# A change to a kernel

A Trainium2 kernel in Tile. Each change is traced through the code before it is run; then its result is given, and at the end why.

## The inputs

From the reference program:

~~~python
D_MODEL = 1024
BATCH = 1
SEQ = 1024
DEPTH = 1
HEAD_DIM = 64
SWA_Q_HEADS = 8
SWA_KV_HEADS = 2
SWA_GROUP = SWA_Q_HEADS // SWA_KV_HEADS
WINDOW = 128
FOX_HEADS = 4
MLA_HEADS = 4
MLA_Q_RANK = 256
MLA_KV_RANK = 128
MLA_NOPE_DIM = 64
MLA_ROPE_DIM = 32
MLA_V_DIM = 64
ROPE_THETA = 10000.0
REL_BUCKETS = 32
REL_MAX_DIST = 128
D_FF = 2816
CONV_WIDTH = 3
Q_BLOCK = 128
EPS = 1e-6
NEG_INF = -1e30
SWA_WIDTH = SWA_Q_HEADS * HEAD_DIM
FOX_WIDTH = FOX_HEADS * HEAD_DIM
MLA_WIDTH = MLA_HEADS * MLA_V_DIM
MIX_WIDTH = SWA_WIDTH + FOX_WIDTH + MLA_WIDTH
SWA_COLS = (SWA_Q_HEADS + 2 * SWA_KV_HEADS) * HEAD_DIM
FOX_COLS = 3 * FOX_HEADS * HEAD_DIM + FOX_HEADS
MLA_COLS = MLA_Q_RANK + MLA_KV_RANK + MLA_ROPE_DIM
IN_COLS = SWA_COLS + FOX_COLS + MLA_COLS
MLA_QK_DIM = MLA_NOPE_DIM + MLA_ROPE_DIM
kernel_name = "hymba_swa_fox_mla_convffn_trunk"
_drawn_inputs = setup_inputs
def setup_inputs(seed: int = 0) -> dict:
    key = jax.random.key(seed)
    ks = jax.random.split(key, 20)
    L, D = DEPTH, D_MODEL
    f32 = jnp.float32
    def nrm(k, shape, scale):
        return jax.random.normal(k, shape, f32) * scale
    def gain(k, shape):
        return 1.0 + 0.05 * jax.random.normal(k, shape, f32)
    return {
        "x": jax.random.normal(ks[0], (BATCH, SEQ, D), f32),
        "attn_pre_norm": gain(ks[1], (L, D)),
        "w_in": nrm(ks[2], (L, D, IN_COLS), D ** -0.5),
        "forget_bias": 2.0 + 0.5 * jax.random.normal(ks[3], (L, FOX_HEADS), f32),
        "swa_sinks": nrm(ks[4], (L, SWA_Q_HEADS), 0.5),
        "rel_bias": nrm(ks[5], (REL_BUCKETS, SWA_Q_HEADS), 0.5),
        "q_latent_norm": gain(ks[6], (L, MLA_Q_RANK)),
        "w_uq": nrm(ks[7], (L, MLA_Q_RANK, MLA_HEADS * MLA_QK_DIM), MLA_Q_RANK ** -0.5),
        "kv_latent_norm": gain(ks[8], (L, MLA_KV_RANK)),
        "w_ukv": nrm(ks[9], (L, MLA_KV_RANK, MLA_HEADS * (MLA_NOPE_DIM + MLA_V_DIM)), MLA_KV_RANK ** -0.5),
        "group_norm": gain(ks[10], (L, MIX_WIDTH)),
        "w_out": nrm(ks[11], (L, MIX_WIDTH, D), MIX_WIDTH ** -0.5),
        "attn_post_norm": gain(ks[12], (L, D)),
        "ffn_pre_norm": gain(ks[13], (L, D)),
        "w_up": nrm(ks[14], (L, D, 2 * D_FF), D ** -0.5),
        "conv_w": nrm(ks[15], (L, CONV_WIDTH, 2 * D_FF), CONV_WIDTH ** -0.5),
        "conv_b": nrm(ks[16], (L, 2 * D_FF), 0.02),
        "w_down": nrm(ks[17], (L, D_FF, D), D_FF ** -0.5),
        "ffn_post_norm": gain(ks[18], (L, D)),
    }
def setup_inputs(seed=0):
    import zlib
    import numpy as np
    out = dict(_drawn_inputs(seed))
    spreads = {}
    factors = {'swa_sinks': 8.0, 'q_latent_norm': 2.715, 'conv_b': 3.423}
    for name, (base, spread) in spreads.items():
        noise = np.random.default_rng([zlib.crc32(name.encode()), seed]).standard_normal(out[name].shape)
        drawn = base * np.exp(spread * noise) if base else spread * noise
        out[name] = __import__('jax').numpy.asarray(drawn.astype(out[name].dtype))
    for name, factor in factors.items():
        out[name] = (out[name] * factor).astype(out[name].dtype)
    return out
~~~

## The kernel

This version passes the check below. Parts that the changes do not touch are left out, as marked.

~~~python
from contextlib import ExitStack
import numpy as np
import concourse.bass as bass
import concourse.tile as tile
from concourse import mybir
from concourse._compat import with_exitstack
F32 = mybir.dt.float32
F32R = mybir.dt.float32r
BF16 = mybir.dt.bfloat16
AF = mybir.ActivationFunctionType
ALU = mybir.AluOpType
AX = mybir.AxisListType
PSUM = bass.MemoryType.PSUM
DRAM = bass.MemoryType.DRAM
P = 128
SEQ = 1024
D = 1024
NT = SEQ // P
NK = D // P
DFF = 2816
NC2 = DFF // P
EPS = 1e-6
NEG = -1e30
FORDER = ("K1a K1b Q1a Q1b rope CAa CAb CKa CKb Csq CBa CBb Qsq Css Crb k0 k1 Qss v0 v1 v2 v3 KAa Qrb KAb q0 q1 q2 q3 "
          "VAa VAb A2a SV A1a A1b A0a A0b A3a A3b MB A2b")
NFILL = (1, 3, 5)
# ... lines 27 to 33 stand in the diff
ENG = {"cth": "V", "ctl": "G", "uph": "V", "upl": "V", "dnh": "A", "dnl": "G", "tgh": "V", "tgl": "V", "woh": "A",
# ... lines 35 to 66 stand in the diff
    V, A, G, T = nc.vector, nc.scalar, nc.gpsimd, nc.tensor
    cst = ctx.enter_context(tc.tile_pool(name="cst", bufs=1))
    slots = ctx.enter_context(tc.tile_pool(name="slots", bufs=SLOTS))
    small = ctx.enter_context(tc.tile_pool(name="small", bufs=6))
    dram = ctx.enter_context(tc.tile_pool(name="dram", bufs=1, space=DRAM))
    ps2 = ctx.enter_context(tc.tile_pool(name="ps2", bufs=2, space=PSUM))
    ps1 = ctx.enter_context(tc.tile_pool(name="ps1", bufs=2, space=PSUM))
    def E(k):
        return {"A": A, "V": V, "G": G}[ENG[k]]
    def scale_by(dst, src, s, eng):
        if eng is A:
            A.mul(dst, src, s)
        else:
            eng.tensor_scalar(out=dst, in0=src, scalar1=s, scalar2=None, op0=ALU.mult)
    def S(name, dt=F32, shape=(P, 1024), tag="s", bufs=None):
        return slots.tile(list(shape), dt, tag=tag, name=name, bufs=bufs)
    def sm(name, w, dt=F32):
        return small.tile([P, w], dt, tag=f"sm{w}", name=name)
    def bank(name, tag="mm", shape=(P, 512)):
        tag = TAGS.get(name, tag)
        return (ps2 if tag == "sc" else ps1).tile(list(shape), F32, tag=tag, name=name)
    def banks(name, shape=(P, 1024)):
        return ps2.tile(list(shape), F32, tag="sc", name=name)
    def load(dst, src):
        dst = dst.bitcast(F32) if dst.dtype == F32R else dst
        src = src.bitcast(F32) if src.dtype == F32R else src
        nc.sync.dma_start(out=dst, in_=src)
    def const(name, shape, src, dt=F32):
# ... lines 95 to 97 left out
    def blk(i, n=P):
        return slice(i * n, (i + 1) * n)
    def rstd(dst, ssq, n):
        w = ssq.shape[-1]
        v = sm("var", w)
        V.tensor_scalar(out=v, in0=ssq, scalar1=1.0 / n, scalar2=EPS, op0=ALU.mult, op1=ALU.add)
        G.tensor_tensor(out=dst, in0=v, in1=mhalf[:, 0:w], op=ALU.pow)
    def square_sum(dst, src):
        for c in range(dst.shape[-1]):
            s = src[:, blk(c, 512)] if dst.shape[-1] > 1 else src
            j = small.tile([P, 512], BF16, tag="junk", name="junk", bufs=1)
            A.activation(j[:, 0:s.shape[-1]], s, AF.Square, accum_out=dst[:, c:c + 1])
# ... lines 110 to 115 left out
        V.tensor_tensor(out=dst, in0=h[:, :, 0], in1=h[:, :, 1], op=ALU.add)
    def copy_hi(dst, src, eng):
        if eng is V:
            V.tensor_copy(dst, src)
        else:
            A.copy(dst, src)
    def sub(dst, x, hi, eng=None):
        (eng or G).tensor_tensor(out=dst, in0=x, in1=hi.bitcast(F32), op=ALU.subtract)
    def mm3(ps, lh, ll, rh, rl, start, stop):
        T.matmul(ps, lhsT=lh, rhs=rh, start=start, stop=False)
        T.matmul(ps, lhsT=lh, rhs=rl, start=False, stop=False)
        T.matmul(ps, lhsT=ll, rhs=rh, start=False, stop=stop)
    KF0, QF0, CKV, CQ, KF1, QF1, KA, VA, QA = 0, 1, 2, 3, 5, 6, 7, 8, 9
    TG = 292
    wkeys = []
    ctile = {"K1": KF1, "Q1": QF1, "CK": CKV, "CA": CQ, "CB": CQ + 1, "KA": KA, "VA": VA}
    ctile.update({f"A{j}": QA + j for j in range(4)})
    for i in (KF0, QF0):
        wkeys.append((("ct", i), a["wqk"][i], 1024))
    for j in range(4):
        wkeys.append((("tg", j), a["wtg"][j], 2 * TG))
    forder = FORDER.split()
    for s in forder:
        if s[:2] in ctile and s[2] == "a":
            wkeys.append((("ct", ctile[s[:2]]), a["wqk"][ctile[s[:2]]], 1024))
        elif s == "k0":
            wkeys.append((("ukv", 0), a["w_ukv"], 512))
        elif s == "q0":
# ... lines 144 to 153 stand in the diff
    def w_ahead(ld, sp):
        while wpos[0] < min(ld, len(wkeys)):
            key, src, n = wkeys[wpos[0]]
            wpos[0] += 1
            wraw[key] = S("wraw")
            load(wraw[key][:, 0:n], src)
        while wpos[1] < min(sp, len(wkeys)):
            key, src, n = wkeys[wpos[1]]
            wpos[1] += 1
            raw = wraw.pop(key)[:, 0:n]
            hi, lo = S("wh", F32R), S("wl", F32R)
            if key[0] == "wo":
                scale_by(raw, raw, g_grp[:, key[1]:key[1] + 1], E("wog"))
            e = key[0] if key[0] in ("up", "dn", "tg", "wo") else "ct"
            copy_hi(hi[:, 0:n], raw, E(e + "h"))
            sub(lo[:, 0:n], raw, hi[:, 0:n], E(e + "l"))
            wsp[key] = (hi, lo)
    def W(key, ld=LD, sp=SP):
        j = windex[key]
        w_ahead(j + ld, j + sp)
        return wsp[key]
    pp = const("pp", [P, 27], a["pp"])
    g_pre, g_ql, g_kvl, g_grp, g_ffn = (pp[:, 0:8], pp[:, 8:10], pp[:, 10:11], pp[:, 11:19], pp[:, 19:27])
    mhalf = cst.tile([P, 8], F32, name="mhalf")
    V.memset(mhalf, -0.5)
    warm = cst.tile([P, 8], F32, name="warm")
# ... lines 180 to 187 stand in the diff
    hTh = [S(f"hTh{k}", F32R) for k in range(NK)]
    hTl = [S(f"hTl{k}", F32R) for k in range(NK)]
    R = S("R")
    def xT_load(c, k, n):
        raw = S("xTraw", F32, (P, 2, 512))
        load(raw[:, 0:n], a["xT"][:, k:k + n, blk(c, 512)])
        return [raw[:, j] for j in range(n)]
    def xT_split(c, k, raw):
        cs = blk(c, 512)
        A.activation(hTh[k][:, cs], raw, AF.Identity, scale=g_pre[:, k:k + 1])
        V.scalar_tensor_tensor(out=hTl[k][:, cs], in0=raw, scalar=g_pre[:, k:k + 1], in1=hTh[k][:, cs].bitcast(F32),
                               op0=ALU.mult, op1=ALU.subtract)
    def x_load(c):
        xts = [S("xt") for tt in range(4)]
        for tt in range(4):
# ... lines 203 to 211 left out
        ps = bank("bps", "tp")
        for tt in range(4):
# ... lines 214 to 217 left out
    def ct_mm(ps, i, c):
        wh, wl = W(("ct", i))
        cs = blk(c, 512)
# ... lines 221 to 223 left out
    def ct_evac(ps, i, c):
        if c == 0:
            ctmp[i] = S(f"ct{i}")
        if i in (QF0, QF1) or i >= QA:
            V.scalar_tensor_tensor(out=ctmp[i][:, blk(c, 512)], in0=ps, scalar=0.125, in1=R[:, blk(c, 512)],
                                   op0=ALU.mult, op1=ALU.mult)
        else:
            V.tensor_tensor(out=ctmp[i][:, blk(c, 512)], in0=ps, in1=R[:, blk(c, 512)], op=ALU.mult)
        if c == 1 and i not in (VA, CKV, CQ, CQ + 1):
            load(cd[i], ctmp[i])
    cd = dram.tile([13, P, SEQ], F32, name="cd")
    vfd = dram.tile([NT, P, 256], F32, name="vfd")
    mvd = dram.tile([NT, P, 256], F32, name="mvd")
    mqd = dram.tile([4, P, SEQ], F32, name="mqd")
    mkd = dram.tile([2, P, SEQ], F32, name="mkd")
    krd = dram.tile([64, SEQ], F32, name="krd")
    fqd = dram.tile([4, 4, SEQ], F32, name="fqd")
    fkd = dram.tile([4, 4, SEQ], F32, name="fkd")
# ... lines 242 to 247 stand in the diff
    for j in range(2):
        wsp[wkeys[j][0]] = w0[j][1:]
    wpos[0] = wpos[1] = 2
    def w0_load(j, c):
        load(w0[j][0][:, blk(c, 512)], wkeys[j][1][:, blk(c, 512)])
    def w0_split(j, c):
        raw, hi, lo = [w[:, blk(c, 512)] for w in w0[j]]
        copy_hi(hi, raw, V)
        sub(lo, raw, hi)
    w0_load(0, 0)
    raws = xT_load(0, 0, 1)
    w0_load(1, 0)
    raws += xT_load(0, 1, 1) + xT_load(0, 2, 2)
# ... lines 261 to 266 left out
    fb, sink = vecs[:, 0:4], vecs[:, 4:12]
# ... lines 268 to 271 left out
    with tc.manual_schedule(engines={A.engine, V.engine, G.engine}):
        for c in range(2):
            for k in range(NK):
# ... lines 275 to 279 left out
                for j, ps in enumerate((pk, pq)):
                    _, wh, wl = w0[j]
# ... lines 282 to 285 left out
    def tg_mm(ps, t):
        w = [W(("tg", j), 1, 1) for j in range(4)]
        for k in range(NK):
            wh, wl = w[k // 2]
            cs = blk(k % 2, TG)
# ... lines 291 to 294 left out
        ps = bank("pstg")
# ... lines 296 to 299 left out
        V.tensor_tensor(out=Z[:, :, t], in0=vt[:, 256:260], in1=fb, op=ALU.add)
# ... lines 301 to 317 left out
    def bias_line():
        rb = sm("rb", 8)
# ... lines 320 to 323 left out
        load(ml[0:8, 0:384], a["mline"])
        ps = bank("bps", "tp")
        T.matmul(ps[0:8, 0:384], lhsT=rb[0:32], rhs=ol[0:32, 0:384], start=True, stop=True)
        V.tensor_tensor(out=ml[0:8, 0:384], in0=ps[0:8, 0:384], in1=ml[0:8, 0:384], op=ALU.add)
# ... lines 328 to 334 stand in the diff
    identb = const("identb", [P, P], a["identb"], BF16)
    maskb = const("maskb", [P, P], a["maskb"], BF16)
    nsink = cst.tile([P, 8], F32, name="nsink")
    tc.keep_in_program_order(V.tensor_scalar(out=nsink, in0=sink, scalar1=-1.0, scalar2=None, op0=ALU.mult))
# ... lines 339 to 342 left out
    def forget():
        z = Z.rearrange("p h t -> p (h t)")
        e = sm("fe", 32)
        V.scalar_tensor_tensor(out=e, in0=z, scalar=-1.0, in1=z, op0=ALU.mult, op1=ALU.min)
        A.activation(e, e, AF.Exp)
        A.activation(e, e, AF.Ln, bias=ones[:, 0:1])
        lf = sm("flf", 32)
        V.scalar_tensor_tensor(out=lf, in0=z, scalar=0.0, in1=e, op0=ALU.min, op1=ALU.subtract)
# ... lines 351 to 356 left out
        ps = bank("fps", "tp")
# ... lines 358 to 367 left out
    def rope_k():
        cs = S("ropecs")
# ... lines 370 to 373 left out
        tmp = S("krt")
        t1, t2 = kr[:, :, 0:16], kr[:, :, 16:32]
# ... lines 376 to 382 left out
        for c in range(2):
            tp = bank("tpk", "tp")
# ... lines 385 to 391 left out
    def lat_split(j, c):
        cs = blk(c, 512)
# ... lines 394 to 397 left out
        V.scalar_tensor_tensor(out=lat[j][1][:, cs], in0=ctmp[j][:, cs], scalar=g, in1=lat[j][0][:, cs].bitcast(F32),
                               op0=ALU.mult, op1=ALU.subtract)
    def lat_sq(js):
        sq = [S("lsq") for j in js]
# ... lines 402 to 406 left out
    def lat_ssq(js):
        x = 0 if js[0] == CKV else 1
        sq = lat["sq", js[0]]
        ps = bank("psl", "tp")
# ... lines 411 to 415 left out
    def lat_rb(x):
# ... lines 417 to 419 left out
        for c in range(2):
            cs = blk(c, 512)
# ... lines 422 to 434 left out
    def mla_v(t2):
        wh, wl = W(("ukv", 0))
        ps = bank("psmv")
# ... lines 438 to 441 left out
        for j in range(2):
            A.mul(vt[:, j], ps[:, blk(j, 256)], rlat[:, 0, 2 * t2 + j:2 * t2 + j + 1])
        load(mvd[2 * t2:2 * t2 + 2].rearrange("j p c -> p j c"), vt)
    def mla_q(h):
        wh, wl = W(("uq", 0))
        qt = S("mqt")
        for c in range(2):
            ps = bank("psmq")
            for j in range(2):
                ws = slice(j * 512 + h * P, j * 512 + (h + 1) * P)
                mm3(ps, wh[:, ws], wl[:, ws], lat[CQ + j][0][:, blk(c, 512)], lat[CQ + j][1][:, blk(c, 512)], j == 0, j == 1)
            V.tensor_tensor(out=qt[:, blk(c, 512)], in0=ps, in1=rbl[1][:, blk(c, 512)], op=ALU.mult)
        load(mqd[h], qt)
    def dup(src, name):
        t = S(name)
# ... lines 457 to 467 stand in the diff
        if h % 2 == 0:
            vr = S("vr", F32, (P, NT, P))
            load(vr, src[:, :, 64 * h:64 * h + 128].rearrange("t p c -> p t c"))
            for e in range(2):
                v = S("v", F32R, (P, NT, P))
                es = blk(e, 64)
                copy_hi(v[:, :, 0:64], vr[:, :, es], E("vh"))
                sub(v[:, :, 64:128], vr[:, :, es], v[:, :, 0:64], E("vl"))
                vals[key, h + e] = v
        return vals[key, h]
    def fox_prep(h):
        rows = blk(h % 2, 64)
        el = E(f"fl{h}")
        kraw = dup(cd[(KF0, KF1)[h // 2], rows, :], "fkr")
        qraw = dup(cd[(QF0, QF1)[h // 2], rows, :], "fqr")
        kk, kl = S("fk", F32R), S("fkl", F32R)
# ... lines 484 to 491 left out
        heads["f", h] = dict(passes=[(q2, 128, kk), (qf, 68, kl)], v=values("f", h, vfd),
                             k=h // 2, e=h % 2, d=8 + h)
    def mla_prep(h):
# ... lines 495 to 499 left out
        copy_hi(kh, kraw, E("mk"))
        sub(kl, kraw, kh, E("ml"))
        qh, ql = S("mqh", F32R), S("mql", F32R)
        copy_hi(qh, qraw, E("mq"))
        sub(ql, qraw, qh, E("ml"))
        heads["m", h] = dict(passes=[(qh, 128, kh), (ql, 128, kh), (qh, 128, kl)], v=values("m", h, mvd),
# ... lines 506 to 514 stand in the diff
        return pt
    def add_halves(dst, src, e):
        es, xs = blk(e, 64), blk(1 - e, 64)
        t = small.tile([P, 256], F32, tag="ot", name="ot", bufs=2)
        tv = t if len(src.shape) == 2 else t.rearrange("p (a b) -> p a b", b=P)
        copy_hi(tv[es], src[xs], E("ah"))
        V.tensor_tensor(out=dst[es], in0=src[es], in1=tv[es], op=ALU.add)
    def dense_A(hd, pr):
        passes = hd["passes"]
        res = []
        sc = None
        for ii in range(2):
            i = 2 * pr + ii
# ... lines 528 to 533 left out
            elif n == 640:
                off = 128
            c0 = 0
            while c0 < n:
                c1 = min(n, (off + c0) // 512 * 512 + 512 - off)
                for x, (ql, rows, kl) in enumerate(passes):
                    T.matmul(sc[:, off + c0:off + c1], lhsT=ql[0:rows, blk(i)], rhs=kl[0:rows, c0:c1],
                             start=x == 0, stop=x == len(passes) - 1)
                    if c1 == n and x == 0:
                        T.matmul(sc[:, off + n - P:off + n], lhsT=identb, rhs=maskb, start=False, stop=False)
                c0 = c1
            s = sc[:, off:off + n]
# ... lines 546 to 552 stand in the diff
    def dense_B(hd, pr, pp_):
        acc = bank("accd")
        for jp in range(pr + 1):
            tp = bank("tpd", "tp")
            d = int(jp == pr)
            for jj in range(2):
                j = 2 * jp + jj
                for ii in range(2):
# ... lines 561 to 572 stand in the diff
    bias = [None, None]
    def make_bias():
        base = bd[0:1, 0:1]
        for g in range(2):
            bias[g] = S(f"bias{g}", F32, (P, 4, 256))
            load(bias[g], bass.AP(tensor=base.tensor, offset=base.offset + 4 * g * 384 + 127,
                                  ap=[[8 * 384 - 1, P], [384, 4], [1, 256]]))
    va = []
    def swa_values():
        va.extend(S(f"va{g}", F32R, (P, NT, P)) for g in range(2))
        for c in range(2):
            tp = bank("tpv", "tp", (P, 4, P))
            for tt in range(4):
                T.transpose(tp[:, tt], ctmp[VA][:, blk(4 * c + tt)], ident)
            for g in range(2):
                ts_ = blk(c, 4)
                src = tp[:, :, blk(g, 64)]
# ... lines 590 to 592 left out
    def swa_keys():
        for g in range(2):
            raw = dup(cd[KA, blk(g, 64), :], "skr")
            kk, kl = S("sk", F32R), S("skl", F32R)
# ... lines 597 to 601 left out
    def swa_q(n):
        raw = S("sqr", F32, (P, 8, P))
        src = cd[QA:QA + 4].rearrange("j (e r) c -> r (j e) c", e=2)[:, :, blk(n)]
        load(raw[0:64], src)
        load(raw[64:128], src)
        q = S("sq", F32R, (P, 8, P))
        copy_hi(q, raw, E("sq"))
        for g in range(2):
            rows, cols = blk(1 - g, 64), blk(g, 4)
            sub(q[rows, cols], raw[rows, cols], q[rows, cols], E("sql"))
        swq[n] = q
    def swa_A(n, g):
        kk, kl = swk[g]
        q = swq[n]
        sc = banks("scs", (P, 4, 256))
        k0 = 0 if n else 128
        ks = slice((n - 1) * P + k0, (n + 1) * P)
# ... lines 619 to 625 stand in the diff
        V.tensor_reduce(out=mx, in_=p[:, :, k0:], axis=AX.X, op=ALU.max, negate=True)
        V.tensor_tensor(out=nm, in0=mx, in1=nsink[:, gs], op=ALU.min)
        V.tensor_tensor(out=es, in0=sink[:, gs], in1=nm, op=ALU.add)
        A.activation(es, es, AF.Exp)
        for h in range(4):
            A.activation(p[:, h, k0:], p[:, h, k0:], AF.Exp, bias=nm[:, h:h + 1],
                         accum_out=den[:, n, 4 * g + h:4 * g + h + 1])
        V.tensor_tensor(out=den[:, n, gs], in0=den[:, n, gs], in1=es, op=ALU.add)
        return p
    def swa_B(n, g, p, oA):
        acc = bank("accs", "mm", (P, 4, P))
        ws = (0, 1) if n else (1,)
        for w in ws:
            tp = bank("tps", "tp")
            for h in range(4):
# ... lines 641 to 647 stand in the diff
    rga = cst.tile([P, NT], F32, name="rga")
    def mixed1(t, part, oA=None):
        on = S("on", F32, (P, 512))
        hs = blk(part, 8)
        rd = sm("rden", 8)
        V.reciprocal(rd, den[:, t, hs])
        tp = bank("tpo", "tp")
        for j in range(4):
            T.transpose(tp[:, blk(j)], oA[:, j] if part == 0 else oBC[t // 2][:, j, blk(t % 2)], ident)
        V.tensor_tensor(out=on.rearrange("p (h c) -> p h c", c=64), in0=tp.rearrange("p (h c) -> p h c", c=64),
                        in1=rd.rearrange("p (h o) -> p h o", o=1).broadcast_to([P, 8, 64]), op=ALU.mult)
        gs = (slice(0, 512),) if part == 0 else (slice(0, 256), slice(256, 512))
        sq = sm("gsq", len(gs))
        for j, g in enumerate(gs):
# ... lines 662 to 671 left out
    def mixed2(t, part):
        on = tokT[t, part]
        o = S("ohl", F32R, (P, 2, 4, P))
        tp = bank("tpo2", "tp")
# ... lines 676 to 685 left out
    def out_proj(t, part):
        wo = [W(("wo", 4 * part + k), 1, 1) for k in range(4)]
        o = tokT[t, part]
        first = t not in zt
# ... lines 690 to 692 left out
        for hf in range(2):
            hs = blk(hf, 512)
# ... lines 695 to 701 left out
            elif first:
                copy_hi(z[:, hs], ps, E("z"))
            else:
                V.tensor_tensor(out=z[:, hs], in0=ps, in1=z[:, hs], op=ALU.add)
    def post(t):
        z = zt.pop(t)
        xt = xr.pop(t)
        sq, r = sm("zsq", 1), sm("zr", 1)
        square_sum2(sq, [z])
        rstd(r, sq, D)
        V.scalar_tensor_tensor(out=z, in0=z, scalar=r, in1=env["gpost"], op0=ALU.mult, op1=ALU.mult)
        (V if t >= NT - 2 else E("pa")).tensor_tensor(out=z, in0=z, in1=xt, op=ALU.add)
        load(x2d[blk(t), :], z)
        sq2, r2 = sm("zsq", 1), sm("zr", 1)
        square_sum2(sq2, [z])
# ... lines 717 to 773 stand in the diff
        ct_evac(ps, i, c)
        if CKV <= i < KF1:
            lat_split(i, c)
    fsteps = {"rope": (0.9, rope_k), "Csq": (0, step(lat_sq, (CKV,))), "Css": (1.7, step(lat_ssq, (CKV,))),
              "Qsq": (0, step(lat_sq, (CQ, CQ + 1))), "Qss": (1.7, step(lat_ssq, (CQ, CQ + 1))),
              "Crb": (1.2, step(lat_rb, 0)), "Qrb": (1.2, step(lat_rb, 1)), "SV": (0.9, swa_values),
              "MB": (0.1, make_bias)}
    for j in range(4):
        fsteps[f"v{j}"] = (0.7, step(mla_v, j))
        fsteps[f"q{j}"] = (2.6, step(mla_q, j))
        fsteps[f"k{j}"] = (1.3, step(mla_k, j))
    for s, i in ctile.items():
# ... lines 786 to 801 left out
    for key, prep in (("f", fox_prep), ("m", mla_prep)):
# ... lines 803 to 828 left out
    def get_gpost():
        env["gpost"] = S("gpost")
        load(env["gpost"], a["post"][0:1, :].broadcast_to([P, D]))
    def swa_b(n, g):
        if n not in oA:
            oA[n] = S("oA", F32, (P, 4, P))
        swa_B(n, g, P_.pop((n, g)), oA[n])
    def swa_a(n, g):
        P_[n, g] = swa_A(n, g)
    last = units[-NL:]
# ... lines 839 to 844 stand in the diff
        steps[f"U{j}"] = step(unit, *last[j])
    per = {"Q": swa_q, "A0": lambda n: swa_a(n, 0), "A1": lambda n: swa_a(n, 1), "B0": lambda n: swa_b(n, 0),
           "B1": lambda n: swa_b(n, 1), "M10": lambda n: mixed1(n, 0, oA.pop(n)), "M11": lambda n: mixed1(n, 1),
           "M20": lambda n: mixed2(n, 0), "M21": lambda n: mixed2(n, 1), "O1": lambda n: out_proj(n, 1),
           "O0": lambda n: out_proj(n, 0), "P": post, "X": x_again}
    seq = [(at, f) for s, at in ABS.items() for f in [steps[s]]]
    for s, at in REL.items():
        seq += [(n + at, step(per[s], n)) for n in range(1 if s == "Q" else 0, NT)]
    seq.sort(key=lambda x: x[0])
    for j, (key, h, pr) in enumerate(units[:-NL]):
        if pr == PH[j // 4]:
            prep_next()
        unit(key, h, pr)
        budget[0] += RH[j // 4] * (1.2 + 1.3 * pr)
        if budget[0] > 0:
            run_fill(cost=budget)
# ... lines 861 to 913 stand in the diff
    c["triu"] = np.triu(np.ones((P, P), np.float32))
    import ml_dtypes
    c["identb"] = np.eye(P, dtype=np.float32).astype(ml_dtypes.bfloat16)
    c["maskb"] = np.where(np.arange(P)[None, :] > np.arange(P)[:, None], NEG, 0.0).astype(ml_dtypes.bfloat16)
# ... lines 918 to 942 left out
def layouts(i):
# ... lines 944 to 961 left out
    cw = np.concatenate([f["conv_w"][0], f["conv_b"]], axis=0)
# ... lines 963 to 983 left out
~~~

## The check

Each version is built for the chip and then run in the instruction-level simulator with its race detector on. The run must end, and the outputs must be finite and agree with the reference within bounds. A version can fail by a data race, a semaphore race, a deadlock, NaN or inf, wrong values, a read of memory that it has not written, or a refusal by the build. The simulator fills memory that was never written with NaN and refuses most reads of bytes that still belong to an earlier tile. Tile gives a tile its slot at its first write; tiles of one tag take their slots in the order in which the code first writes them, while other ready work may be reordered; a deadlock over slots is found when the kernel is built. The race detector takes semaphore waits and drains, with what follows from them, as order. Queue order serves between TensorE's matmuls and transposes, except in the row-tile case below; on another engine it does not order a compute instruction's write after an earlier compute instruction's read, whatever the distance. It also counts as data races, when nothing orders them, two engines on one PSUM bank and 32-partition quadrant, reads included; two matmuls from different row tiles of one tiling mode into one bank and quadrant; and two Pool instructions in which different Q7 cores both read or both write the same 16 partitions, the cores being counted from each operand's start partition. A wait on an engine's compute instruction covers its earlier compute instructions. Most reads of SBUF or PSUM bytes last written under another tensor's name are refused, padding included.

## Change 1, to the kernel above

~~~diff
--- before.py
+++ after.py
@@ -27,7 +27,7 @@
 RH = (1.002, 1.147, 1.241, 1.2, 1.96, 0.699)
 PH = (1, 2, 2, 0, 1, 2)
 LD, SP = 4, 2
-SLOTS = 43
+SLOTS = 41
 TAGS = {"tpd": "tp", "tps": "tp", "accd": "mm", "accs": "mm", "tpo": "sc", "tpo2": "tp", "tph": "tp", "pso": "mm",
         "psl": "tp", "bps": "tp", "psct": "mm", "psmk": "mm", "psmv": "tp", "psmq": "mm", "tpv": "tp", "bps2": "tp",
         "tpk": "tp"}
@@ -35,32 +35,22 @@
        "wol": "G", "wog": "G", "fk": "V", "fq": "A", "fl0": "G", "fl1": "G", "fl2": "G", "fl3": "G", "mk": "A",
        "mq": "V", "ml": "G", "vh": "V", "vl": "V", "pth": "A", "ah": "A", "sk": "V", "skl": "G", "sq": "V",
        "sql": "G", "m2": "A", "z": "A", "pm": "V", "pa": "G", "guh": "A", "m1": "G", "lat": "A", "kc": "V"}
-NF = 4
+NF = 6
 NL = 8
-GROUPS = (3,) * 6 + (4,)
-PRE = (0, NC2, 1, NC2 + 1, 2)[:NF]
+CHUNKS = (2, 3, 3)
+NS = sum(CHUNKS)
+GROUPS = ((16, 17, 18), (19, 20, 21))
+PRE = (0, NC2, 1, NC2 + 1, 2, NC2 + 2)[:NF]
+NP = NF // 2
+PB = 6
 ABS = {"PN": -3.91, "U0": -3.427, "keys": -7.788, "w0": -4.979, "U1": -3.23, "w1": -3.623, "U2": -2.305,
        "w2": -2.806, "gpost": -2.965, "U3": -1.233, "w3": -0.594, "q0": -1.659, "w4": 0.013, "w5": 1.081,
        "w6": 1.144, "w7": 1.978, "U4": -1.137, "U5": -0.206, "U6": 0.041, "U7": 0.919, "DB": 1.772, "H00": 7.856,
        "F00": 10.308, "H01": 8.644, "F01": 10.708, "H02": 8.81, "F02": 11.089, "H03": 8.98, "F03": 11.447,
        "H10": 11.264, "H11": 11.311, "H12": 11.375, "H13": 11.394, "F10": 11.547, "F11": 11.631, "F12": 11.969,
-       "F13": 12.11}
+       "F13": 12.11, "T0": 11.41, "T1": 11.42, "F04": 11.5, "F05": 11.52, "F14": 12.2, "F15": 12.3}
 REL = {"Q": -0.965, "A0": 0.595, "A1": 0.092, "M10": 2.221, "B0": 1.243, "M11": 0.739, "O1": 2.446, "B1": 1.525,
        "M20": 2.627, "M21": 1.902, "O0": 2.761, "P": 3.706, "X": 1.747}
-def fsteps2():
-    s = []
-    i0 = 0
-    for n in GROUPS:
-        i1 = i0 + n
-        for i in range(i0 + 1, i1):
-            s += [("up", (i,)), ("up", (NC2 + i,))]
-        if i1 < NC2:
-            s.append(("up", (i1,)))
-        s.append(("dn", tuple(range(i0, i1))))
-        if i1 < NC2:
-            s.append(("up", (NC2 + i1,)))
-        i0 = i1
-    return s
 @with_exitstack
 def trunk_kernel(ctx: ExitStack, tc: tile.TileContext, a: dict, out: bass.AP):
     nc = tc.nc
@@ -144,10 +134,8 @@
             wkeys.append((("uq", 0), a["w_uq"], 1024))
     for k in (4, 5, 6, 7, 0, 1, 2, 3):
         wkeys.append((("wo", k), a["w_out"][k], 1024))
-    wkeys.append((("up", 0), a["w_up"][0], 1024))
-    wkeys.append((("up", NC2), a["w_up"][NC2], 1024))
-    for key, i in fsteps2():
-        wkeys += [((key, j), a["w_up" if key == "up" else "w_down"][j], 1024) for j in i]
+    for i in PRE:
+        wkeys.append((("up", i), a["w_up"][i], 1024))
     windex = {k[0]: j for j, k in enumerate(wkeys)}
     wraw, wsp = {}, {}
     wpos = [0, 0]
@@ -180,8 +168,6 @@
     A.copy(warm, mhalf)
     ones = cst.tile([P, P], F32, name="ones")
     V.memset(ones, 1.0)
-    ptb = [cst.tile([P, 2, 5 * P], F32R, name=f"pt{j}") for j in range(2)]
-    npt = [0]
     rst = cst.tile([P, NT], F32, name="rst")
     den = cst.tile([P, NT, 16], F32, name="den")
     ident = cst.tile([P, P], F32, name="ident")
@@ -242,6 +228,7 @@
     bd0 = dram.tile([8, 384], F32, name="bd0")
     bd = dram.tile([P, 8 * 384], F32, name="bd")
     x2d = dram.tile([SEQ, D], F32, name="x2d")
+    gd = dram.tile([NC2, P, SEQ], F32, name="gd")
     def step(f, *x):
         return lambda: f(*x)
     w0 = [(S("wraw"), S("wh", F32R), S("wl", F32R)) for j in range(2)]
@@ -328,7 +315,7 @@
         load(bd0, ml[0:8, 0:384])
         flat = bd0.rearrange("h u -> (h u)").rearrange("(o n) -> o n", o=1)
         for j in range(4):
-            t = S("bl", F32, (P, 768), tag="p", bufs=4)
+            t = S("bl", F32, (P, 768), tag="p", bufs=PB)
             load(t, flat[:, blk(j, 768)].broadcast_to([P, 768]))
             load(bd[:, blk(j, 768)], t)
     bias_line()
@@ -457,11 +444,6 @@
         load(t[0:64, :], src)
         load(t[64:128, :], src)
         return t
-    z0 = S("z0")
-    V.memset(z0[:, 0:P], 0.0)
-    for t in ptb:
-        for x in range(2):
-            V.tensor_copy(t[:, x, 0:P], z0[:, 0:P])
     heads = {}
     vals = {}
     def values(key, h, src):
@@ -506,9 +488,8 @@
                              k=2 + h // 2, e=h % 2, d=12 + h)
     oBC = {}
     def pt_evac(tp, b0=0):
-        pt = ptb[npt[0] % 2]
-        npt[0] += 1
-        cs = slice(P + b0 * P, 5 * P)
+        pt = S("pt", F32R, (P, 2, 512), tag="pt", bufs=2)
+        cs = slice(b0 * P, 4 * P)
         with tc.high_priority(100):
             copy_hi(pt[:, 0, cs], tp[:, b0 * P:], E("pth"))
             sub(pt[:, 1, cs], tp[:, b0 * P:], pt[:, 0, cs], V)
@@ -546,7 +527,7 @@
             nm = sm("nm", 1)
             with tc.high_priority(100):
                 V.tensor_reduce(out=nm, in_=s, axis=AX.X, op=ALU.max, negate=True)
-            p = S("pd", tag="p", bufs=4)
+            p = S("pd", tag="p", bufs=PB)
             A.activation(p[:, 0:n], s, AF.Exp, bias=nm, accum_out=den[:, i, hd["d"]:hd["d"] + 1])
             res.append(p)
         return res
@@ -561,12 +542,15 @@
                     if j <= 2 * pr + ii:
                         T.transpose(tp[:, blk(2 * jj + ii + (d if jj == 0 else 0))], pp_[ii][:, blk(j)], ident)
             pt = pt_evac(tp, d)
-            for jj in range(2):
-                j = 2 * jp + jj
+            ops = [(2 * jp, slice(d * P, (2 + d) * P), slice(0, 256)), (2 * jp + 1, slice((2 + d) * P, 512), slice(d * P, 256))]
+            if d and pr:
+                ops = ops[::-1]
+            elif d:
+                ops = [(0, slice(P, 2 * P), slice(0, P)), (0, slice(2 * P, 3 * P), slice(P, 256)), ops[1]]
+            for o, (j, bs, cs) in enumerate(ops):
                 for x in range(2):
-                    b = pt[:, x].rearrange("p (b c) -> p b c", c=P)
-                    T.matmul(acc[:, 0:256], lhsT=hd["v"][:, j], rhs=b[:, 0::4] if d and jj else b[:, 1 + 2 * jj + d:3 + 2 * jj + d],
-                             start=j == 0 and x == 0, stop=j == 2 * pr + 1 and x == 1)
+                    T.matmul(acc[:, cs], lhsT=hd["v"][:, j], rhs=pt[:, x, bs], start=j == 0 and x == 0,
+                             stop=d == 1 and x == 1 and (o == len(ops) - 1 or (o == 0 and not pr)))
         if pr not in oBC:
             oBC[pr] = S(f"oBC{pr}", F32, (P, 4, 256))
         add_halves(oBC[pr][:, hd["k"]], acc[:, 0:256], hd["e"])
@@ -619,7 +603,7 @@
         for h in range(4):
             T.matmul(sc[:, h, k0:], lhsT=q[:, 4 * g + h], rhs=kk[:, ks], start=True, stop=False)
             T.matmul(sc[:, h, k0:], lhsT=q[:, 4 * g + h], rhs=kl[:, ks], start=False, stop=True)
-        p = S("ps", F32, (P, 4, 256), tag="p", bufs=4)
+        p = S("ps", F32, (P, 4, 256), tag="p", bufs=PB)
         V.tensor_tensor(out=p[:, :, k0:], in0=sc[:, :, k0:], in1=bias[g][:, :, k0:], op=ALU.add)
         mx, nm, es = sm("mx4", 4), sm("nm4", 4), sm("es4", 4)
         gs = blk(g, 4)
@@ -641,7 +625,7 @@
                 T.transpose(tp[:, blk(h)], p[:, h, blk(w)], ident)
             pt = pt_evac(tp)
             for x in range(2):
-                T.matmul(acc, lhsT=va[g][:, n - 1 + w], rhs=pt[:, x, P:], start=w == ws[0] and x == 0, stop=w == 1 and x == 1)
+                T.matmul(acc, lhsT=va[g][:, n - 1 + w], rhs=pt[:, x], start=w == ws[0] and x == 0, stop=w == 1 and x == 1)
         for e in range(2):
             add_halves(oA[:, blk(g, 2)], acc[:, e::2], e)
     tokT = {}
@@ -717,57 +701,144 @@
         rstd(r2, sq2, D)
         scale_by(z, z, r2, E("pm"))
         h2z[t] = z
-    h2h, h2l = {}, {}
+    h2h, h2l, h2r = {}, {}, {}
     def h2_T(c, ks=range(NK // 2)):
         for k2 in ks:
             hi, lo = S("h2h", F32R, (P, 2, 512)), S("h2l", F32R, (P, 2, 512))
             h2h[c, k2], h2l[c, k2] = hi, lo
+            if c == 1:
+                h2r[c, k2] = S("h2r", F32, (P, 2, 512))
             for kk in range(2):
                 k = 2 * k2 + kk
                 tp = bank("tph", "tp")
                 for tt in range(4):
                     T.transpose(tp[:, blk(tt)], h2z[4 * c + tt][:, blk(k)], ident)
                 g = g_ffn[:, k:k + 1]
-                A.activation(hi[:, kk], tp, AF.Identity, scale=g)
-                V.scalar_tensor_tensor(out=lo[:, kk], in0=tp, scalar=g, in1=hi[:, kk].bitcast(F32),
-                                       op0=ALU.mult, op1=ALU.subtract)
+                A.activation(hi[:, kk] if c == 0 else h2r[c, k2][:, kk], tp, AF.Identity, scale=g)
+                if c == 0:
+                    V.scalar_tensor_tensor(out=lo[:, kk], in0=tp, scalar=g, in1=hi[:, kk].bitcast(F32),
+                                           op0=ALU.mult, op1=ALU.subtract)
+            if c == 1:
+                A.copy(hi, h2r[c, k2])
+                sub(lo, h2r[c, k2], hi, V)
+            else:
+                h2r[c, k2] = S("h2r", F32, (P, 2, 512))
+                G.tensor_tensor(out=h2r[c, k2], in0=hi.bitcast(F32), in1=lo.bitcast(F32), op=ALU.add)
     cw = const("cw", [P, 2 * NC2, 4], a["cw"])
-    gu, ut = {}, {}
-    edge = cst.tile([P, 2 * NC2, 2], F32, name="edge")
+    ct2 = {}
     def up(i, c, alt=False):
         wh, wl = W(("up", i))
         ps = bank("psv") if alt else banks("psu", (P, 512))
         for k in range(NK):
             mm3(ps, wh[:, blk(k)], wl[:, blk(k)], h2h[c, k // 2][:, k % 2], h2l[c, k // 2][:, k % 2], k == 0, k == NK - 1)
         if c == 0:
-            ut[i] = S("u")
-        u = ut[i]
-        w = cw[:, i]
-        b0 = 512 * c
-        A.activation(u[:, b0:b0 + 512], ps, AF.Identity, bias=w[:, 3:4], scale=w[:, 2:3])
-        for d in (1, 2):
-            V.scalar_tensor_tensor(out=u[:, b0 + d:b0 + 512], in0=ps[:, 0:512 - d], scalar=w[:, 2 - d:3 - d],
-                                   in1=u[:, b0 + d:b0 + 512], op0=ALU.mult, op1=ALU.add)
-        if c == 0:
-            V.tensor_copy(edge[:, i], ps[:, 510:512])
-        else:
-            for d in (1, 2):
-                V.scalar_tensor_tensor(out=u[:, 512:512 + d], in0=edge[:, i, 2 - d:2], scalar=w[:, 2 - d:3 - d],
-                                       in1=u[:, 512:512 + d], op0=ALU.mult, op1=ALU.add)
-        halves = i % NC2 == NC2 - 1
-        if c == 0 and not halves:
-            return
-        cs = blk(c, 512) if halves else slice(0, 1024)
-        if i < NC2:
-            A.activation(u[:, cs], u[:, cs], AF.Gelu_apprx_tanh)
-        else:
-            if i - NC2 not in gu:
-                gu[i - NC2] = (S("guh", F32R), S("gul", F32R))
-            gt = ut[i - NC2]
-            hi, lo = gu[i - NC2]
-            V.tensor_tensor(out=u[:, cs], in0=gt[:, cs], in1=u[:, cs], op=ALU.mult)
-            copy_hi(hi[:, cs], u[:, cs], E("guh"))
-            sub(lo[:, cs], u[:, cs], hi[:, cs], V if halves else G)
+            ct2[i] = S("C", tag="p", bufs=PB)
+        A.copy(ct2[i][:, blk(c, 512)], ps)
+        if c == 1 and i >= NC2:
+            for _, f in conv_gate(i - NC2, "s"):
+                f()
+    def conv_gate(j, tag="p"):
+        us = {}
+        def ident_(i):
+            us[i] = S("u", tag=tag, bufs=PB if tag == "p" else None)
+            A.activation(us[i], ct2[i], AF.Identity, bias=cw[:, i, 3:4], scale=cw[:, i, 2:3])
+        def tap(i, d):
+            V.scalar_tensor_tensor(out=us[i][:, d:], in0=ct2[i][:, 0:SEQ - d], scalar=cw[:, i, 2 - d:3 - d], in1=us[i][:, d:],
+                                   op0=ALU.mult, op1=ALU.add)
+            if d == 2:
+                del ct2[i]
+        def gate():
+            A.activation(us[j], us[j], AF.Gelu_apprx_tanh)
+        def prod():
+            u = us[NC2 + j]
+            V.tensor_tensor(out=u, in0=us[j], in1=u, op=ALU.mult)
+            load(gd[j], u)
+        up_ = NC2 + j
+        return [(6.35, lambda: ident_(j)), (6.6, lambda: tap(j, 1)), (7.45, lambda: tap(j, 2)), (7.5, lambda: ident_(up_)),
+                (8.2, gate), (8.45, lambda: tap(up_, 1)), (11.45, lambda: tap(up_, 2)), (12.45, prod)]
+    def tt(eng, out_, x, y, op):
+        eng.tensor_tensor(out=out_, in0=x, in1=y, op=op)
+    hB = {}
+    def h2_forms(k2):
+        pairs = {"B11": (0, k2), "B12": (1, k2), "B21": (0, k2 + 2), "B22": (1, k2 + 2)}
+        for n, key in pairs.items():
+            hB[n, k2] = (h2h[key], h2l[key])
+        b11, b12, b21, b22 = (h2r.pop(pairs[n]) for n in ("B11", "B12", "B21", "B22"))
+        t1 = S("hf", F32, (P, 2, 512))
+        tt(V, t1, b12, b11, ALU.subtract)
+        tt(V, b12, b22, b12, ALU.subtract)
+        tt(V, b22, b12, b11, ALU.add)
+        tt(G, b21, b21, b22, ALU.subtract)
+        for n, x in (("T2", b22), ("T1", t1), ("T3", b12), ("T4", b21)):
+            hi, lo = S("hTf", F32R, (P, 2, 512)), S("hTf", F32R, (P, 2, 512))
+            A.copy(hi, x)
+            sub(lo, x, hi, V)
+            hB[n, k2] = (hi, lo)
+    FA = {"P1": "A11", "P2": "A12", "P3": "S4", "P4": "A22", "P5": "S1", "P6": "S2", "P7": "S3"}
+    FB = {"P1": "B11", "P2": "B21", "P3": "B22", "P4": "T4", "P5": "T1", "P6": "T2", "P7": "T3"}
+    LO, HI = slice(0, 512), slice(512, 1024)
+    def split(x, eng=None):
+        f = S("wf", F32R, (P, 2, 512))
+        A.copy(f[:, 0], x)
+        sub(f[:, 1], x, f[:, 0], eng or V)
+        return f
+    def up_pair(j, at):
+        it = []
+        e, f, ps = {}, {}, {}
+        def raws():
+            e["g"], e["u"] = S("wraw"), S("wraw")
+            load(e["g"], a["w_up"][j])
+            load(e["u"], a["w_up"][NC2 + j])
+        def q(n):
+            return {"A11": e["g"][:, LO], "A12": e["g"][:, HI], "A21": e["u"][:, LO], "A22": e["u"][:, HI]}[n]
+        def s13(n):
+            if "t" not in e:
+                e["t"] = S("sf")
+            if n == "S1":
+                tt(G, e["t"][:, LO], q("A21"), q("A22"), ALU.add)
+            else:
+                tt(G, e["t"][:, HI], q("A11"), q("A21"), ALU.subtract)
+        def form(n):
+            x = {"S1": lambda: e["t"][:, LO], "S3": lambda: e["t"][:, HI], "S2": lambda: q("A21"),
+                 "S4": lambda: q("A12")}.get(n, lambda: q(n))()
+            f[n] = split(x)
+        it += [(-10.9, raws), (-4.6, step(s13, "S1")), (-4.1, step(s13, "S3")),
+               (-3.55, lambda: tt(G, q("A21"), e["t"][:, LO], q("A11"), ALU.subtract)),
+               (-0.6, lambda: tt(G, q("A12"), q("A12"), q("A21"), ALU.subtract))]
+        for n, tm in (("A11", -3.7), ("A12", -2.7), ("S2", -1.7), ("S1", -0.7), ("S3", 0.3), ("S4", 1.3), ("A22", 2.3)):
+            it.append((tm, step(form, n)))
+        def prod(n):
+            if n == "P6":
+                e["xz"] = banks("xz")
+            ps[n] = {"P1": lambda: bank("p1", "mm"), "P2": lambda: bank("p2", "tp"), "P6": lambda: e["xz"][:, LO],
+                     "P5": lambda: e["xz"][:, HI], "P7": lambda: bank("p7", "mm"), "P3": lambda: bank("p3", "tp"),
+                     "P4": lambda: banks("p4", (P, 512))}[n]()
+            fa = f.pop(FA[n])
+            for k in range(4):
+                hi, lw = hB[FB[n], k // 2]
+                mm3(ps[n], fa[:, 0, blk(k)], fa[:, 1, blk(k)], hi[:, k % 2], lw[:, k % 2], k == 0, k == 3)
+        for x, n in enumerate(("P1", "P2", "P6", "P5", "P7", "P3", "P4")):
+            it.append((x, step(prod, n)))
+        def s1():
+            e["s"] = S("sq1", tag="pt", bufs=2)
+            A.copy(e["s"][:, LO], ps["P1"])
+        def c11():
+            ct2[j] = S("C", tag="p", bufs=PB)
+            tt(V, ct2[j][:, LO], ps["P2"], e["s"][:, LO], ALU.add)
+        def s5():
+            e["q"] = S("sq2", tag="pt", bufs=2)
+            A.copy(e["q"][:, LO], ps["P5"])
+        def rest():
+            s, q_ = e["s"], e["q"]
+            ct2[NC2 + j] = S("C", tag="p", bufs=PB)
+            tt(V, q_[:, HI], ps["P7"], s[:, HI], ALU.add)
+            tt(G, s[:, HI], s[:, HI], q_[:, LO], ALU.add)
+            tt(G, ct2[NC2 + j][:, HI], q_[:, HI], q_[:, LO], ALU.add)
+        it += [(1.1, s1), (2.1, c11), (3.1, lambda: tt(V, e["s"][:, HI], ps["P6"], e["s"][:, LO], ALU.add)), (4.1, s5),
+               (5.1, rest), (6.1, lambda: tt(V, ct2[j][:, HI], ps["P3"], e["s"][:, HI], ALU.add)),
+               (7.1, lambda: tt(V, ct2[NC2 + j][:, LO], ps["P4"], e["q"][:, HI], ALU.add))]
+        it += conv_gate(j)
+        return [(at + tm, fn) for tm, fn in it]
     def fill_ct(i, c):
         ps = bank("psct")
         ct_mm(ps, i, c)
@@ -839,6 +910,8 @@
     steps = {"keys": swa_keys, "q0": step(swa_q, 0), "gpost": get_gpost, "PN": prep_next, "DB": lambda: dense_B(*pend[0]),
              **{f"H{c}{k}": step(h2_T, c, (k,)) for c in range(2) for k in range(NK // 2)},
              **{f"F{c}{j}": step(up, i, c, j % 2 == 1 and c == 1) for c in range(2) for j, i in enumerate(PRE)}}
+    for k in range(2):
+        steps[f"T{k}"] = step(h2_forms, k)
     for j in range(8):
         steps[f"w{j}"] = step(w_ahead, wo_i + min(8, j + 3), wo_i + j + 1)
     for j in range(NL):
@@ -861,53 +934,169 @@
     run_fill()
     for _, f in seq:
         f()
-    yacc = {}
-    def up_tile(i):
-        up(i, 0)
-        up(i, 1)
-    def down(grp, first, final):
-        w = [W(("dn", i)) for i in grp]
-        if final:
-            gff = S("gff")
-            load(gff, a["post"][1:2, :].broadcast_to([P, D]))
+    items = []
+    for j in range(NP, NC2):
+        items += up_pair(j, 7 * (j - NP))
+    tau = 7.0 * (NC2 - NP)
+    yacc, touched = {}, set()
+    dorder = ("P1", "P2", "P6", "P5", "P3", "P7", "P4")
+    def acc_of(n, t):
+        key, hf = {"P2": (t, 0), "P3": (t, 1), "P4": (t + 4, 0), "P7": (t + 4, 1), "P1": (("a", t), 0),
+                   "P6": (("a", t), 1), "P5": (("b", t // 2), t % 2)}[n]
+        if key not in yacc:
+            yacc[key] = S("y")
+        return yacc[key][:, blk(hf, 512)]
+    nb = [0]
+    def next_bank():
+        nb[0] += 1
+        r = nb[0] % 3
+        return bank("dm", "mm") if r == 0 else bank("dt", "tp") if r == 1 else banks("ds", (P, 512))
+    def dn_chunk(pairs, at):
+        n = len(pairs)
+        raw, tmp, forms, ps, it = {}, {}, {}, {}, []
+        def raws(p):
+            raw[p] = [S("draw") for x in range(4)]
+            for x, src in enumerate((gd[p], a["w_down"][p], gd[NS + p], a["w_down"][NS + p])):
+                load(raw[p][x], src)
+        def q(p, m):
+            g1, w1, g2, w2 = raw[p]
+            return {"A11": g1[:, LO], "A21": g1[:, HI], "A12": g2[:, LO], "A22": g2[:, HI], "B11": w1[:, LO],
+                    "B12": w1[:, HI], "B21": w2[:, LO], "B22": w2[:, HI]}[m]
+        def sums(p, m):
+            if p not in tmp:
+                tmp[p] = tuple(S("sf") if pairs[0] == 0 else S("sf", tag="p", bufs=PB) for x in range(2))
+            ts, tb = tmp[p]
+            if m == "S1":
+                tt(G, ts[:, LO], q(p, "A21"), q(p, "A22"), ALU.add)
+            elif m == "T1":
+                tt(G, tb[:, LO], q(p, "B12"), q(p, "B11"), ALU.subtract)
+            elif m == "S2":
+                tt(G, ts[:, HI], ts[:, LO], q(p, "A11"), ALU.subtract)
+            elif m == "T2":
+                tt(G, tb[:, HI], q(p, "B22"), tb[:, LO], ALU.subtract)
+            elif m == "S4":
+                tt(G, q(p, "A12"), q(p, "A12"), ts[:, HI], ALU.subtract)
+            elif m == "T4":
+                tt(G, q(p, "B21"), q(p, "B21"), tb[:, HI], ALU.subtract)
+            elif m == "S3":
+                tt(G, q(p, "A21"), q(p, "A11"), q(p, "A21"), ALU.subtract)
+            elif m == "T3":
+                tt(G, q(p, "B12"), q(p, "B22"), q(p, "B12"), ALU.subtract)
+        def form(p, m, side):
+            x = {"S1": lambda: tmp[p][0][:, LO], "S2": lambda: tmp[p][0][:, HI], "T1": lambda: tmp[p][1][:, LO],
+                 "T2": lambda: tmp[p][1][:, HI], "S3": lambda: q(p, "A21"), "S4": lambda: q(p, "A12"),
+                 "T3": lambda: q(p, "B12"), "T4": lambda: q(p, "B21")}.get(m, lambda: q(p, m))()
+            forms[p, m] = split(x)
+        def prod(name, t):
+            ps[t] = next_bank()
+            for x, p in enumerate(pairs):
+                fa, fb = forms[p, FA[name]], forms[p, FB[name]]
+                mm3(ps[t], fa[:, 0, blk(t)], fa[:, 1, blk(t)], fb[:, 0], fb[:, 1], x == 0, x == n - 1)
+        def take(name, t):
+            y = acc_of(name, t)
+            if (name, t) not in touched:
+                touched.add((name, t))
+                A.copy(y, ps[t])
+            else:
+                tt(V, y, ps[t], y, ALU.add)
+        for e, p in enumerate(pairs):
+            it.append((-5 + 0.7 * e, step(raws, p)))
+        order = [(p, m) for p in pairs for m in ("S1", "T1", "S2", "T2")]
+        for x, (p, m) in enumerate(order):
+            it.append((-3.2 + 0.55 * x, step(sums, p, m)))
+        late = [(p, "S4") for p in pairs] + [(p, m) for p in pairs for m in ("S3", "T3")] + [(p, "T4") for p in pairs]
+        for x, (p, m) in enumerate(late):
+            it.append((n + 0.8 + 0.6 * x, step(sums, p, m)))
+        for x, name in enumerate(dorder):
+            t0 = x * n
+            for e, p in enumerate(pairs):
+                for s_, m in enumerate((FA[name], FB[name])):
+                    it.append((t0 - n - 0.6 + (2 * e + s_) / 2, step(form, p, m, s_)))
+            for t in range(4):
+                it.append((t0 + t * n / 4, step(prod, name, t)))
+                it.append((t0 + (t + 1) * n / 4 + 0.1, step(take, name, t)))
+        return [(at + tm, fn) for tm, fn in it], 7 * n
+    p0 = 0
+    for n in CHUNKS:
+        it, d = dn_chunk(tuple(range(p0, p0 + n)), tau)
+        items += it
+        p0 += n
+        tau += d
+    def combine(t):
+        ac = {k: acc_of(k, t) for k in dorder}
+        return [lambda: tt(V, ac["P2"], ac["P2"], ac["P1"], ALU.add), lambda: tt(G, ac["P6"], ac["P6"], ac["P1"], ALU.add),
+                lambda: tt(V, ac["P1"], ac["P6"], ac["P5"], ALU.add), lambda: tt(V, ac["P3"], ac["P3"], ac["P1"], ALU.add),
+                lambda: tt(G, ac["P6"], ac["P6"], ac["P7"], ALU.add), lambda: tt(V, ac["P7"], ac["P6"], ac["P5"], ALU.add),
+                lambda: tt(V, ac["P4"], ac["P4"], ac["P6"], ALU.add)]
+    gffs = []
+    def get_gff():
+        gffs.append(S("gff"))
+        load(gffs[0], a["post"][1:2, :].broadcast_to([P, D]))
+    def final(t):
+        y, gff = yacc[t], gffs[0]
+        xt = S("x2r")
+        load(xt, x2d[blk(t), :])
+        sq = sm("ysq2", 2)
+        for c in range(2):
+            hs = blk(c, 512)
+            square_sum(sq[:, c:c + 1], y[:, hs])
+            (V if t == NT - 1 and c else G).tensor_tensor(out=y[:, hs], in0=y[:, hs], in1=gff[:, hs], op=ALU.mult)
+        s_, r = sm("zs", 1), sm("zr", 1)
+        V.tensor_reduce(out=s_, in_=sq, axis=AX.X, op=ALU.add)
+        rstd(r, s_, D)
+        for hf in range(2):
+            hs = blk(hf, 512)
+            V.scalar_tensor_tensor(out=y[:, hs], in0=y[:, hs], scalar=r, in1=xt[:, hs], op0=ALU.mult, op1=ALU.add)
+            if t == NT - 1:
+                load(out[0, blk(t), hs], y[:, hs])
+        if t < NT - 1:
+            load(out[0, blk(t), :], y)
+    def dn_group(tiles, at, last):
+        n = len(tiles)
+        raw, fg, fw, ps, it = {}, {}, {}, {}, []
+        def raws(i):
+            raw[i] = S("draw"), S("draw")
+            load(raw[i][0], gd[i])
+            load(raw[i][1], a["w_down"][i])
+        def form(i, x):
+            hi, lo = S("gf", F32R), S("gf", F32R)
+            A.copy(hi, raw[i][x])
+            sub(lo, raw[i][x], hi, V)
+            (fw if x else fg)[i] = hi, lo
+        def prod(t, c):
+            ps[t, c] = next_bank()
+            for x, i in enumerate(tiles):
+                mm3(ps[t, c], fg[i][0][:, blk(t)], fg[i][1][:, blk(t)], fw[i][0][:, blk(c, 512)], fw[i][1][:, blk(c, 512)],
+                    x == 0, x == n - 1)
+        def take(t, c):
+            y = yacc[t][:, blk(c, 512)]
+            tt(V, y, ps[t, c], y, ALU.add)
+            if last and c == 1:
+                final(t)
+        for e, i in enumerate(tiles):
+            it.append((-6 + 0.5 * e, step(raws, i)))
+            for x in range(2):
+                it.append((-4.5 + e * 1.4 + 0.7 * x, step(form, i, x)))
         for t in range(NT):
-            ends = (512, 768, 1024) if final and t == NT - 1 else (512, 1024)
-            if first:
-                yacc[t] = S(f"y{t}")
-            y = yacc[t]
-            if final:
-                sq = sm(f"ysq{len(ends)}", len(ends))
-                xt = S("x2r")
-                load(xt, x2d[blk(t), :])
-            for c, e in enumerate(ends):
-                hs = slice(ends[c - 1] if c else 0, e)
-                ps = bank("psd", "mm" if c % 2 else "tp")[:, 0:hs.stop - hs.start]
-                for x, i in enumerate(grp):
-                    mm3(ps, gu[i][0][:, blk(t)], gu[i][1][:, blk(t)], w[x][0][:, hs], w[x][1][:, hs],
-                        x == 0, x == len(grp) - 1)
-                if first:
-                    A.copy(y[:, hs], ps)
-                else:
-                    V.tensor_tensor(out=y[:, hs], in0=ps, in1=y[:, hs], op=ALU.add)
-                if final:
-                    square_sum(sq[:, c:c + 1], y[:, hs])
-                    (V if t == NT - 1 and c else G).tensor_tensor(out=y[:, hs], in0=y[:, hs], in1=gff[:, hs], op=ALU.mult)
-            if final:
-                s, r = sm("zs", 1), sm("zr", 1)
-                V.tensor_reduce(out=s, in_=sq, axis=AX.X, op=ALU.add)
-                rstd(r, s, D)
-                for hf in range(2):
-                    hs = blk(hf, 512)
-                    V.scalar_tensor_tensor(out=y[:, hs], in0=y[:, hs], scalar=r, in1=xt[:, hs], op0=ALU.mult, op1=ALU.add)
-                    if t == NT - 1:
-                        load(out[0, blk(t), hs], y[:, hs])
-                if t < NT - 1:
-                    load(out[0, blk(t), :], y)
-    for key, i in fsteps2():
-        if key == "dn":
-            down(i, i[0] == 0, i[-1] == NC2 - 1)
-        elif i[0] not in PRE:
-            up_tile(i[0])
+            for c in range(2):
+                t0 = (2 * t + c) * n / 4
+                it.append((t0, step(prod, t, c)))
+                it.append((t0 + n / 4 + 0.1, step(take, t, c)))
+        return [(at + tm, fn) for tm, fn in it], 4 * n
+    t_plain = tau
+    for g, tiles in enumerate(GROUPS):
+        it, d = dn_group(tiles, tau, g == len(GROUPS) - 1)
+        items += it
+        tau += d
+    def combine_step(t, x):
+        combine(t)[x]()
+    for x in range(28):
+        items.append((t_plain + 0.9 + 0.35 * x, step(combine_step, x // 7, x % 7)))
+    items.append((t_plain + 4, get_gff))
+    items.sort(key=lambda x: x[0])
+    with tc.manual_schedule(engines={A.engine, V.engine, G.engine, T.engine}):
+        for _, f in items:
+            f()
 def constants():
     c = {}
     c["ident"] = np.eye(P, dtype=np.float32)
~~~

### Trace

1. Hunks in order.
- `SLOTS` 43→41; `CHUNKS`, `GROUPS`, `PRE` (6 entries), `PB=6` and new `ABS` times; `fsteps2` removed.
- `wkeys` ends with the six `PRE` up tiles.
- `ptb` and its zero columns go; `pt_evac` draws tag "pt", 2 bufs, (P,2,512).
- DRAM tile `gd` is added; tag "p" grows from 4 to 6.
- `dense_B` gets new operand slices; `swa_B` reads `pt[:, x]`.
- `h2_T` adds `h2r`; `up` stores raw products `C`; `conv_gate`, `h2_forms` and `up_pair` are new.
- `steps` gains T0 and T1.
- The tail becomes a seven-product scheme (`dn_chunk`, `combine`) plus `dn_group`, under `manual_schedule`, TensorE included.

2. Space. Old: 47×4096 + 2×5120 = 202752 bytes, plus `edge` at 352. New: (41+6+2)×4096 = 200704. The tracked total shrinks. PSUM tags stay "sc" 2×2 banks, "mm" 2 and "tp" 2, which is 8 banks.

3. Does `dense_B` read `pt` columns nobody wrote? With d=0, transposes fill blocks 0..3 and the ops read 0:256 and 256:512. With d=1, jj=0 fills blocks 1 and 2, jj=1 with ii=1 fills block 3, and `pt_evac(tp, 1)` copies 128:512. The ops read 128:384 and 384:512, all written. At pr=0 two starts hit one bank: op 0 finishes both x passes on columns 0:128, then op 1's start clears the bits but not the data, as the Trainium skill's PSUM page states. Columns 0:128 get no further matmul, and op 2 adds onto 128:256, whose bits op 1 set. For pr>0 only j=0 in the d=0 trip starts. `swa_B` reads 512 columns after `pt_evac(tp)` writes 512. Closed.

4. Is the up algebra right? `h2_forms`: t1=B12−B11; b12=B22−B12=T3; b22=T3+B11=T2; b21=B21−T2. Weights: S1=A21+A22, S3=A11−A21, A21←S1−A11=S2, A12←A12−S2=S4. Form A12 at −2.7 precedes its overwrite at −0.6, and S3 at −4.1 precedes the A21 overwrite at −3.55. Results: C11=P1+P2; s HI=P1+P6; q HI=that+P7; s HI+=P5; C22=q HI+P5; C12=P3+s HI; C21=P4+q HI, with plus correct because T4 is negated. Each consumer time (1.1, 2.1, 3.1, 4.1, 5.1, 6.1, 7.1) follows its product (0..6). The G operations touch only SBUF; each V addition has one PSUM input.

5. Convolution: gate `ident_` at 6.35 follows C12 at 6.1; up `ident_` at 7.5 follows 7.1. Taps cover `us[d:]` from `C[0:SEQ-d]` across both halves, so no edge store is needed. `del ct2[i]` follows tap 2.

6. Down algebra, with the order of in-place sums. For n=3, form A12 runs by 1.4 while `S4` overwrites from 3.8; B21 is formed by 1.9 and T4 overwrites from 8.6. Sums end by 10.4, before the T4 forms at 14.9. For n=2, S4 is at 2.8 and T4 ends at 7.0, before the forms at 9.9. `combine`: P2+=P1, P6+=P1, P1=P6+P5, P3+=P1, P6+=P7, P7=P6+P5, P4+=P6, all four quadrants right. Could a plain `take` pollute P7 in (t+4, HI) before it is consumed? For t=3, x=25 runs at 9.65 and take(7,1) at 12.1; for t=0, 2.3 against 7.6. Closed.

7. Who writes `gd` before it is read? gd[0..2] come from the inline `conv_gate` in F11, F13 and F15; gd[3..21] come from `up_pair`. The last is at 126+12.45=138.45. Chunk reads reach gd[15], stored near 90.45; groups read gd[16..21] from 189−6=183. Code order is right and the Tile layer tracks the DRAM tile.

8. Tag "p". F00..F05 take six C tiles, exactly PB. The last `ps` users end at B1, 8.525, before F00 at 10.308. In the pairs: C at 2.1 and 5.1, u at 6.35 and 7.5, last reads 7.45, 11.45 and 12.45; the next pair's C at 9.1 finds three live. Chunks 1 and 2 take 6 `sf`, freed by about 10.4 of 21. Tag "pt" in pairs: s 1.1–6.1, q 4.1–7.1, next s 8.1. Fits.

9. Tag "s" in the manual part, where T, A, V and G are all pinned. Pairs: 12 h2 plus 16 hTf = 28, raws 4, sf 1, wf about 4, giving 37. Chunk n=3: 12 draws, 12 forms, 14 accumulators = 38; by the handover most old draws are gone. Chunk 0 to chunk 1 peaks near 37. The two groups peak near 35 as combine frees the "a" and "b" tiles. All at or below 41.

10. Tag "s" around T1 and F05, before the manual part. In code order T0 and T1 (11.41, 11.42) precede F03..F05 and F10. At the end of T1: h2h/h2l 16, hTf 16, weights of indices 0..3 take 8, raws 4 and 5 take 2: 42, above 41. Does that deadlock? Something coded later must release without a new "s" slot. F11 uses `bank("psv")` in tag "mm", needs weight 1, h2 of c=1 and a C tile already held; F13 likewise with weight 3, after F03's "sc" product. None needs a new "s" tile before its matmuls, and this region is not pinned, so ready work may pass. They free 4 tiles. Then index 4: 32+4+2 raws+2=40, and index 5: 32+4+2+1+2=41. That is exactly 41, after which F04, F05 and F10 run and free weight 0 before F11's `u` tiles. The order needed exists, but with no slot to spare.

11. Tag "sc" keeps F05 before F10, so weight 0 cannot help earlier; the fit rests on F11 and F13 moving ahead. Left-out lines could hold another "s" tile at that time; printed users such as `gpost`, `h2z` and `x` tiles end by H13 or the last post at 10.706.

12. PSUM sharing: `xz` puts P6 and P5 in separate 2 KiB halves, hence different banks. `next_bank` cycles three tags of two, and each `take` comes 0.1 after the following product is issued, so no slot waits on a later instruction.

13. Weighing. Algebra, first writes, DRAM order and pinned-section slots all close. The riskiest new access is the last `hTf` and index-5 weight tile in 41 slots, closed by `up(..., alt)` with `bank("psv")` letting F11 and F13 release weights early. The forecast is a pass, with a slot deadlock as the chief alternative.

Verdict before the run: it passes the check (chance of passing: 66 in 100).

### Result

The version passed the check.

## Why change 1 passed

A near version deadlocked:

~~~text
DeadlockException: Deadlock detected!
Tile u_8878 (needed by I-8879, InstActivation from kernel.py::744) is waiting for a slot of tag 'p' of pool 'slots' (bufs=6); all of that tag's slots are held by C_8825, sf_8785, sf_8786, sf_8851, sf_8852, u_8855.
If the tiles on a line above must be live at the same time, raise bufs= for their tag or give some of them another tag.
  line 1169, in kernel: with tile.TileContext(nc, schedule_with_timeline_sim=True) as tc:
~~~

From that version to this one:

~~~diff
--- before.py
+++ after.py
@@ -965,5 +965,5 @@
         def sums(p, m):
             if p not in tmp:
-                tmp[p] = S("sf", tag="p", bufs=PB), S("sf", tag="p", bufs=PB)
+                tmp[p] = tuple(S("sf") if pairs[0] == 0 else S("sf", tag="p", bufs=PB) for x in range(2))
             ts, tb = tmp[p]
             if m == "S1":
~~~

In the near version tag "p" is tightest where the last `up_pair` meets the first down chunk. The pair `j=21` starts at 126 and `tau` is 133. Its up-side `C` comes at 131.1 and is read until `tap(up_, 2)` at 137.45. The gate `u` comes at 132.35 and is read until `prod` at 138.45. The second `u` is due at 133.5.

Chunk 0 has two pairs. Its `sums` first write at 129.8, 130.35, 132.0 and 132.55, so four `sf` tiles are already live. In "p" that makes C + u + 4 sf = 6, which is `PB`, and the second `u` would be a seventh. This matches the message: the holders are one `C`, four `sf` and one `u`, and the waiter is an activation writing `u`, by its timing `ident_(up_)`.

The `sf` tiles are freed only by later steps such as `form` of S1 and T1, whose `A.copy` stands behind that activation in the order fixed by `manual_schedule`. The `C` and the first `u` wait for `tap(up_, 2)` and `prod`, which need the second `u`. Nothing can therefore release a slot.

`S("sf") if pairs[0] == 0` sends chunk 0's four tiles to tag "s", leaving three live tiles in "p". Chunk 1's sums start at 143.8, after `prod`, so its six `sf` tiles fit. The deciding rule, a live tile keeps its slot until its last accessor, comes from the message and the code.

On a chip. No chip run of this version is shown, and a pass in the simulator leaves that open.

The trace in hindsight. The forecast was right. Step 8 came closest: it counted the pairs and "Chunks 1 and 2 take 6 `sf`", but never laid chunk 0's four `sf` over the last pair, the place that decides the near version.

Step 6 is false: "T4 overwrites from 8.6"; the ninth-index term gives 3.8 + 5.4 = 9.2. Step 7 is false: "gd[15], stored near 90.45"; 84 + 12.45 = 96.45. Neither changes an ordering.

Step 9's "near 37" and "near 35" were estimates, and step 11 left hidden lines open. The result settles that doubt and step 10's: 41 slots do not deadlock in this build.

To carry over. Where a phase under a fixed manual order starts before the previous one ends and both draw from one slot tag, add up the live tiles at the handover itself, and check whether every release lies behind the instruction that waits.
